# Hybrid GLA/Fourier diffusion layer: PSUM tiles for the chunk state updates, and the way the side generators advance the adaLN modulation work

A Trainium2 kernel in Tile, reviewed for correctness before it was run.

## The reference

~~~python
import jax, jax.numpy as jnp
from jax import lax
import numpy as np
D_MODEL = 2048
BATCH = 1
SEQ = 128
DEPTH = 1
DEC_BATCH = 1
DEC_SEQ = 256
PAST_LEN = 128
GRID_W = 64
GLA_HEADS = 4
GLA_DK = 128
GLA_DV = 256
GLA_KEY_WIDTH = GLA_HEADS * GLA_DK
GLA_VAL_WIDTH = GLA_HEADS * GLA_DV
GLA_RANK = 16
GLA_TAU = 16.0
FOURIER_GROUPS = 4
FOURIER_GROUP_DIM = 256
FOURIER_WIDTH = FOURIER_GROUPS * FOURIER_GROUP_DIM
IN_COLS = 2 * GLA_KEY_WIDTH + 2 * GLA_VAL_WIDTH + 2 * GLA_RANK + FOURIER_WIDTH
FFN_HIDDEN = ((8 * D_MODEL + 3 * 256 - 1) // (3 * 256)) * 256
N_MOD = 6
EPS = 1e-6
kernel_name = "hybrid_gla_fnet_diffusion_step"
def rmsnorm(x, g):
    xf = x.astype(jnp.float32)
    y = xf * lax.rsqrt(jnp.mean(xf * xf, axis=-1, keepdims=True) + EPS)
    return (y * g.astype(jnp.float32)).astype(x.dtype)
def gla_chunked(q, k, v, log_a, s0, n_chunks):
    bsz, nh, t, dk = q.shape
    dv = v.shape[-1]
    c = t // n_chunks
    qc = q.reshape(bsz, nh, n_chunks, c, dk)
    kc = k.reshape(bsz, nh, n_chunks, c, dk)
    vc = v.reshape(bsz, nh, n_chunks, c, dv)
    lc = log_a.reshape(bsz, nh, n_chunks, c, dk)
    b = jnp.cumsum(lc, axis=3)
    total = b[:, :, :, -1:, :]
    q_in = qc * jnp.exp(b)
    k_in = kc * jnp.exp(-b)
    k_out = kc * jnp.exp(total - b)
    mask = jnp.tril(jnp.ones((c, c), dtype=bool))
    att = jnp.where(mask, jnp.einsum('bhnid,bhnjd->bhnij', q_in, k_in), 0.0)
    o_intra = jnp.einsum('bhnij,bhnjv->bhniv', att, vc)
    decay = jnp.exp(total[:, :, :, 0, :])
    def step(state, xs):
        qi, ko, vi, dec = xs
        o = jnp.einsum('bhid,bhdv->bhiv', qi, state)
        state = state * dec[..., None] + jnp.einsum('bhid,bhiv->bhdv', ko, vi)
        return state, o
    xs = (jnp.moveaxis(q_in, 2, 0), jnp.moveaxis(k_out, 2, 0),
          jnp.moveaxis(vc, 2, 0), jnp.moveaxis(decay, 2, 0))
    s_fin, o_inter = lax.scan(step, s0, xs)
    o = o_intra + jnp.moveaxis(o_inter, 0, 2)
    return o.reshape(bsz, nh, t, dv), s_fin
def mixer(h, s0_f, s0_b, n_chunks, lw):
    bsz, t, _ = h.shape
    proj = h @ lw['w_in']
    splits = np.cumsum([GLA_KEY_WIDTH, GLA_KEY_WIDTH, GLA_VAL_WIDTH, GLA_VAL_WIDTH,
                        GLA_RANK, GLA_RANK]).tolist()
    q, k, v, g, lr_f, lr_b, fo = jnp.split(proj, splits, axis=-1)
    def heads(z, d):
        return z.astype(jnp.float32).reshape(bsz, t, GLA_HEADS, d).transpose(0, 2, 1, 3)
    qh = heads(q, GLA_DK) * (GLA_DK ** -0.5)
    kh = heads(k, GLA_DK)
    vh = heads(v, GLA_DV)
    la_f = heads(jax.nn.log_sigmoid((lr_f @ lw['w_a2_fwd'] + lw['b_a_fwd']).astype(jnp.float32)) / GLA_TAU, GLA_DK)
    la_b = heads(jax.nn.log_sigmoid((lr_b @ lw['w_a2_bwd'] + lw['b_a_bwd']).astype(jnp.float32)) / GLA_TAU, GLA_DK)
    o_f, s_f = gla_chunked(qh, kh, vh, la_f, s0_f.astype(jnp.float32), n_chunks)
    flip = lambda z: jnp.flip(z, axis=2)
    o_b, s_b = gla_chunked(flip(qh), flip(kh), flip(vh), flip(la_b), s0_b.astype(jnp.float32), n_chunks)
    o = o_f + flip(o_b)
    o = o * lax.rsqrt(jnp.mean(o * o, axis=-1, keepdims=True) + EPS)
    o = o * lw['gla_out_norm'].astype(jnp.float32)[None, :, None, :]
    o = o.transpose(0, 2, 1, 3).reshape(bsz, t, GLA_VAL_WIDTH)
    o = (o * jax.nn.silu(g.astype(jnp.float32))).astype(h.dtype)
    fg = fo.astype(jnp.float32).reshape(bsz, t, FOURIER_GROUPS, FOURIER_GROUP_DIM)
    f = jnp.fft.fft2(fg, axes=(1, 3), norm='ortho').real
    f = f.reshape(bsz, t, FOURIER_WIDTH).astype(h.dtype)
    gates = jax.nn.sigmoid(h @ lw['w_gate'] + lw['b_gate'])
    g_a, g_b = jnp.split(gates, 2, axis=-1)
    merged = g_a * (o @ lw['w_br_gla']) + g_b * (f @ lw['w_br_four'])
    return merged @ lw['w_out'], s_f, s_b
def layer(x, cond, s0_f, s0_b, n_chunks, lw):
    mod = jax.nn.silu(cond) @ lw['w_ada'] + lw['b_ada']
    sh1, sc1, ga1, sh2, sc2, ga2 = [m[:, None, :] for m in jnp.split(mod, N_MOD, axis=-1)]
    h = rmsnorm(x, lw['norm_pre_mix']) * (1.0 + sc1) + sh1
    m, s_f, s_b = mixer(h, s0_f, s0_b, n_chunks, lw)
    x = x + ga1 * rmsnorm(m, lw['norm_post_mix'])
    h = rmsnorm(x, lw['norm_pre_ffn']) * (1.0 + sc2) + sh2
    ff = (jax.nn.silu(h @ lw['w_ffn_gate']) * (h @ lw['w_ffn_up'])) @ lw['w_ffn_down']
    x = x + ga2 * rmsnorm(ff, lw['norm_post_ffn'])
    return x, s_f, s_b
def setup_inputs(seed: int = 0) -> dict:
    key = jax.random.key(seed)
    ks = jax.random.split(key, 32)
    f32 = jnp.float32
    nrm = lambda i, shape, s: (jax.random.normal(ks[i], shape, f32) * s)
    gain = lambda i, shape: 1.0 + 0.05 * jax.random.normal(ks[i], shape, f32)
    st_shape = (DEC_BATCH, DEPTH, GLA_HEADS, GLA_DK, GLA_DV)
    return {
        'x_prompt': nrm(0, (BATCH, SEQ, D_MODEL), 1.0),
        'x_sample': nrm(1, (DEC_BATCH, DEC_SEQ, D_MODEL), 1.0),
        'state_gla_fwd': nrm(2, st_shape, 1.0),
        'state_gla_bwd': nrm(3, st_shape, 1.0),
        'c': nrm(4, (DEC_BATCH, D_MODEL), 1.0),
        'c_ctx': nrm(5, (D_MODEL,), 1.0),
        'w_ada': nrm(6, (DEPTH, D_MODEL, N_MOD * D_MODEL), D_MODEL ** -0.5),
        'b_ada': nrm(7, (DEPTH, N_MOD * D_MODEL), 0.02),
        'norm_pre_mix': gain(8, (DEPTH, D_MODEL)),
        'norm_post_mix': gain(9, (DEPTH, D_MODEL)),
        'norm_pre_ffn': gain(10, (DEPTH, D_MODEL)),
        'norm_post_ffn': gain(11, (DEPTH, D_MODEL)),
        'w_in': nrm(12, (DEPTH, D_MODEL, IN_COLS), D_MODEL ** -0.5),
        'w_a2_fwd': nrm(13, (DEPTH, GLA_RANK, GLA_KEY_WIDTH), GLA_RANK ** -0.5),
        'b_a_fwd': nrm(14, (DEPTH, GLA_KEY_WIDTH), 0.1),
        'w_a2_bwd': nrm(15, (DEPTH, GLA_RANK, GLA_KEY_WIDTH), GLA_RANK ** -0.5),
        'b_a_bwd': nrm(16, (DEPTH, GLA_KEY_WIDTH), 0.1),
        'gla_out_norm': gain(17, (DEPTH, GLA_HEADS, GLA_DV)),
        'w_br_gla': nrm(18, (DEPTH, GLA_VAL_WIDTH, D_MODEL), GLA_VAL_WIDTH ** -0.5),
        'w_br_four': nrm(19, (DEPTH, FOURIER_WIDTH, D_MODEL), FOURIER_WIDTH ** -0.5),
        'w_gate': nrm(20, (DEPTH, D_MODEL, 2 * D_MODEL), D_MODEL ** -0.5),
        'b_gate': nrm(21, (DEPTH, 2 * D_MODEL), 0.02),
        'w_out': nrm(22, (DEPTH, D_MODEL, D_MODEL), D_MODEL ** -0.5),
        'w_ffn_gate': nrm(23, (DEPTH, D_MODEL, FFN_HIDDEN), D_MODEL ** -0.5),
        'w_ffn_up': nrm(24, (DEPTH, D_MODEL, FFN_HIDDEN), D_MODEL ** -0.5),
        'w_ffn_down': nrm(25, (DEPTH, FFN_HIDDEN, D_MODEL), FFN_HIDDEN ** -0.5),
    }
def reference(x_prompt, x_sample, state_gla_fwd, state_gla_bwd, c, c_ctx, w_ada, b_ada,
              norm_pre_mix, norm_post_mix, norm_pre_ffn, norm_post_ffn, w_in,
              w_a2_fwd, b_a_fwd, w_a2_bwd, b_a_bwd, gla_out_norm, w_br_gla, w_br_four,
              w_gate, b_gate, w_out, w_ffn_gate, w_ffn_up, w_ffn_down):
    ctx_chunks = x_prompt.shape[1] // GRID_W
    rows = x_sample.shape[1] // GRID_W
    bp = x_prompt.shape[0]
    zero_state = jnp.zeros((bp, GLA_HEADS, GLA_DK, GLA_DV), jnp.float32)
    cond_ctx = c_ctx[None, :]
    xp, xs = x_prompt, x_sample
    new_f, new_b = [], []
    for l in range(DEPTH):
        lw = dict(w_ada=w_ada[l], b_ada=b_ada[l], norm_pre_mix=norm_pre_mix[l],
                  norm_post_mix=norm_post_mix[l], norm_pre_ffn=norm_pre_ffn[l],
                  norm_post_ffn=norm_post_ffn[l], w_in=w_in[l], w_a2_fwd=w_a2_fwd[l],
                  b_a_fwd=b_a_fwd[l], w_a2_bwd=w_a2_bwd[l], b_a_bwd=b_a_bwd[l],
                  gla_out_norm=gla_out_norm[l], w_br_gla=w_br_gla[l], w_br_four=w_br_four[l],
                  w_gate=w_gate[l], b_gate=b_gate[l], w_out=w_out[l],
                  w_ffn_gate=w_ffn_gate[l], w_ffn_up=w_ffn_up[l], w_ffn_down=w_ffn_down[l])
        xp, s_f, s_b = layer(xp, cond_ctx, zero_state, zero_state, ctx_chunks, lw)
        new_f.append(s_f)
        new_b.append(s_b)
        xs, _, _ = layer(xs, c, state_gla_fwd[:, l], state_gla_bwd[:, l], rows, lw)
    new_state_gla_fwd = jnp.stack(new_f, axis=1)
    new_state_gla_bwd = jnp.stack(new_b, axis=1)
    return (xp, xs, new_state_gla_fwd, new_state_gla_bwd)
_drawn_inputs = setup_inputs
def setup_inputs(seed=0):
    import zlib
    import numpy as np
    out = dict(_drawn_inputs(seed))
    spreads = {}
    factors = {'state_gla_fwd': 6.813, 'state_gla_bwd': 6.951, 'gla_out_norm': 3.031, 'b_gate': 8.0}
    for name, (base, spread) in spreads.items():
        noise = np.random.default_rng([zlib.crc32(name.encode()), seed]).standard_normal(out[name].shape)
        drawn = base * np.exp(spread * noise) if base else spread * noise
        out[name] = __import__('jax').numpy.asarray(drawn.astype(out[name].dtype))
    for name, factor in factors.items():
        out[name] = (out[name] * factor).astype(out[name].dtype)
    return out
~~~

## The kernel before

This version failed with a data race:

~~~text
PsumBankConflict: PSUM bank conflict (core 0): PE WRITE(dl_1891) and the earlier PE WRITE(dl_1891) both use PSUM bank 5, partitions 0-31, and nothing orders them: the earlier instruction is PE instruction #1149 and engine PE is only synchronized with PE instructions through #1132. PSUM collision: two Tensor Engine matmuls from different row tiles (stationary operands at SBUF partitions 0 and 64, tiling mode 64x128) write the same PSUM bank quadrant (partitions 0-127 and 0-127) without ordering. The PE array runs different row tiles of one tiling mode concurrently; on trn2 this is NRT error 1004 (PSUM_COLLISION) at 4 or more fp32 columns per matmul and silently wrong sums at 1-2 columns. Order the two with a semaphore wait, or put them on different banks. (neuron-cc's scheduler fences such pairs, in a pass concourse does not run; Tile serializes the accesses to each PSUM bank.)
Prior Instruction I-1892 :  PE Matmult out=[dt.float32@dl_1891_set:[[512, 128], [1, 256]]] in=[dt.float32@vrow_86_set:[[3072, 64], [1, 256]], dt.float32@ko_1762_set:[[384, 64], [1, 128]]] start_tensor_calc=True stop_tensor_calc=True tile_size=(64, 128) tile_position=(0, 0) 
Current Instruction I-1893 :  PE Matmult out=[dt.float32@dl_1891_set+256:[[512, 128], [1, 256]]] in=[dt.float32@vrow_86_set+196608:[[3072, 64], [1, 256]], dt.float32@ko_1762_set+24576:[[384, 64], [1, 128]]] start_tensor_calc=True stop_tensor_calc=True tile_size=(64, 128) tile_position=(64, 0)  update:S[PE_49]+=2
~~~

~~~python
import math
from contextlib import ExitStack
import numpy as np
import concourse.bass as bass
import concourse.tile as tile
from concourse import mybir
from concourse._compat import with_exitstack
from concourse.masks import make_identity
F32 = mybir.dt.float32
F32R = mybir.dt.float32r
U32 = mybir.dt.uint32
AF = mybir.ActivationFunctionType
ALU = mybir.AluOpType
PSUM = bass.MemoryType.PSUM
DRAM = bass.MemoryType.DRAM
P = 128
D = 2048
KT = D // P
TC = 128
TL = 256
T = TC + TL
CH = 64
NH = 4
DK = 128
DV = 256
TAU = 16.0
EPS = 1e-6
FF = 5632
FT = FF // P
FC = 4
NFC = FT // FC
G = 1024
C_TRI = 0
C_MASK = 512
C_SELS = 640
C_SELR = C_SELS + 2
C_CSR = C_SELR + 64
C_CT = C_CSR + 768
C_LT = C_CT + 384
NC = C_LT + 3 * 512
def _constants():
    c = np.zeros((P, NC), np.float32)
    j = np.arange(P)[:, None]
    i = np.arange(P)[None, :]
    same = (j // CH) == (i // CH)
    c[:, 0:128] = (same & (j <= i)) / TAU
    c[:, 128:256] = (same & (j >= i)) / TAU
    c[:, 256:384] = (same & (j > i)) / TAU
    c[:, 384:512] = (same & (j < i)) / TAU
    jc, ic = j % CH, np.arange(CH)[None, :]
    c[:, C_MASK : C_MASK + CH] = jc <= ic
    c[:, C_MASK + CH : C_MASK + 2 * CH] = jc >= ic
    r = np.arange(P)
    for k in range(2):
        c[:, C_SELS + k] = (r % 32) == k
        c[:, C_SELR + 32 * k + k] = 1.0
    ch = np.arange(256)[:, None]
    jj = np.arange(128)[None, :]
    cos = np.cos(2 * np.pi * ((ch * jj) % 256) / 256.0)
    sin = np.sin(2 * np.pi * ((ch * jj) % 256) / 256.0)
    cos2 = cos.copy()
    cos2[:, 0:1] = np.cos(np.pi * ch)
    csr = np.concatenate([cos, cos2, sin], 1)
    c[:, C_CSR : C_CSR + 768] = csr.reshape(2, P, 384).transpose(1, 0, 2).reshape(P, 768)
    for base, n in ((C_CT, TC), (C_LT, TL)):
        t = np.arange(n)
        ang = 2 * np.pi * (np.outer(t, t) % n) / n
        sc = 1.0 / math.sqrt(n * 256)
        for k, m in enumerate((np.cos(ang) * sc, np.sin(ang) * sc, -np.sin(ang) * sc)):
            kk = n // P
            w = kk * n
            c[:, base + k * w : base + (k + 1) * w] = m.reshape(kk, P, n).transpose(1, 0, 2).reshape(P, w)
    return c
@with_exitstack
def tile_step(ctx: ExitStack, tc: tile.TileContext, a, o):
    nc = tc.nc
    PE, ACT, DVE, POOL, SP = nc.tensor, nc.scalar, nc.vector, nc.gpsimd, nc.sync
    ctx.enter_context(nc.allow_non_contiguous_dma(reason="small column loads"))
    const = ctx.enter_context(tc.tile_pool(name="const", bufs=1))
    actp = ctx.enter_context(tc.tile_pool(name="actp", bufs=1))
    wp = ctx.enter_context(tc.tile_pool(name="wp", bufs=4))
    dram = ctx.enter_context(tc.tile_pool(name="dram", bufs=1, space=DRAM))
    cond = const.tile([P, KT, 2], F32, name="cond")
    SP.dma_start(cond, a["cond"])
    spad = const.tile([P, KT, 32], F32, name="spad")
    POOL.memset(spad, 0.0)
    cols = const.tile([P, 6, KT], F32, name="cols_b")
    norms = const.tile([P, 4, KT], F32, name="norms")
    bgate = const.tile([P, 32], F32, name="bgate")
    gnorm = const.tile([P, 8], F32, name="gnorm")
    eps_t = const.tile([P, 1], F32, name="eps_t")
    ones = const.tile([P, P], F32, name="ones")
    POOL.memset(eps_t, EPS)
    POOL.memset(ones, 1.0)
    ident = const.tile([P, P], F32, name="ident")
    make_identity(nc, ident)
    A = {}
    def alloc_A():
        return (
            actp.tile([P, KT, T], F32R, tag="A_hi", name="A_hi"),
            actp.tile([P, KT, T], F32R, tag="A_lo", name="A_lo"),
        )
    hT = alloc_A()
    def prep(src):
        raw = wp.tile([P, G], F32, tag="raw", name="raw", bufs=2)
        hi = wp.tile([P, G], F32R, tag="whi", name="whi")
        lo = wp.tile([P, G], F32R, tag="wlo", name="wlo")
        SP.dma_start(raw, src)
        ACT.copy(hi, raw)
        DVE.tensor_sub(lo, raw, hi.bitcast(F32))
        return hi, lo
    def gemm(dst, w, x, kts, n=P, n0=0, k0=0, first=True, last=True):
        for k in range(kts):
            for j, (wi, xi) in enumerate(((0, 0), (0, 1), (1, 0))):
                PE.matmul(
                    dst, w[wi][:, k * n + n0 : k * n + n0 + P], x[xi][:, k0 + k, :],
                    start=first and k == 0 and j == 0, stop=last and k == kts - 1 and j == 2,
                )
    AHEAD = 3
    def paced(gen, rate):
        due = 0.0
        while True:
            due += rate
            while due >= 1.0:
                due -= 1.0
                if next(gen, 1) is not None:
                    return
            yield
    def run(units, side=None):
        srcs = [g for u in units for g in u[0]]
        ready = [prep(g) for g in srcs[:AHEAD]]
        nxt = [len(ready)]
        def feed():
            if side is not None:
                next(side, None)
            if nxt[0] < len(srcs):
                ready.append(prep(srcs[nxt[0]]))
                nxt[0] += 1
        for gs, body in units:
            body(lambda: ready.pop(0), feed)
    def proj(pool, x, dst):
        def body(take, feed):
            p = pool.tile([P, T], F32, tag="mm", name="pmm")
            for g in range(2):
                gemm(p, take(), x, 8, k0=8 * g, first=g == 0, last=g == 1)
                feed()
            dst(p)
        body.dst = dst
        return body
    def two(w, i):
        return [w[i, 0], w[i, 1]]
    def add_sq(pool, total, src, first):
        if first:
            ACT.activation(total, src, AF.Square)
            return
        sq = pool.tile([P, T], F32, tag="sq", name="sq")
        ACT.activation(sq, src, AF.Square)
        DVE.tensor_add(total, total, sq)
    def tok_sum(dst, src):
        for t in range(3):
            PE.matmul(dst[:, t : t + 1], src[:, t * P : (t + 1) * P], ones[:, 0:1], start=True, stop=True)
    def rsqrt(dst, src, scale):
        ACT.activation(dst, src, AF.Sqrt, bias=eps_t[:, 0:1], scale=scale)
        DVE.reciprocal(dst, dst)
    def rows(pool, dst, r):
        dg = pool.tile([P, T], F32, tag="diag", name="diag", bufs=1)
        for t in range(3):
            DVE.tensor_scalar_mul(dg[:, t * P : (t + 1) * P], ident, r[:, t : t + 1])
        PE.matmul(dst, ones, dg, start=True, stop=True)
    msx = const.tile([P, 3], F32, name="msx")
    vrow = actp.tile([P, 3, 1024], F32, tag="B_hi", name="vrow")
    mods = const.tile([P, 6, KT, 2], F32, name="mods")
    with ExitStack() as s:
        pa = s.enter_context(tc.tile_pool(name="pa", bufs=1))
        pb = s.enter_context(tc.tile_pool(name="pb", bufs=2))
        ps = s.enter_context(tc.tile_pool(name="psA", bufs=1, space=PSUM))
        cst = pa.tile([P, 66], F32, name="cstA")
        SP.dma_start(cst, a["consts"][:, C_SELS : C_SELS + 66])
        SP.dma_start(cols, a["b_ada"])
        slabs = {}
        def load_slab(kb):
            slabs[kb] = pb.tile([P, KT, 256], F32, tag="slab", name="slab", bufs=3)
            SP.dma_start(slabs[kb], a["w_ada1"][kb])
        load_slab(0)
        xn2 = (
            actp.tile([P, 8, T], F32, tag="C_hi", name="xn0"), actp.tile([P, 8, T], F32, tag="C_lo", name="xn1"),
        )
        xn = lambda k: xn2[k // 8][:, k % 8, :]
        for q in range(4):
            SP.dma_start(
                xn2[q // 2][:, 4 * (q % 2) : 4 * (q % 2) + 4, :], a["xT"][:, 4 * q : 4 * q + 4, :],
            )
        SP.dma_start(norms, a["norms"])
        SP.dma_start(bgate, a["b_gate"])
        SP.dma_start(gnorm, a["gnorm"])
        ACT.activation(spad[:, :, 0:2], cond, AF.Silu)
        bsc1 = const.tile([P, 2, KT], F32, name="bsc1")
        DVE.tensor_scalar_add(bsc1[:, 0, :], cols[:, 1, :], 1.0)
        DVE.tensor_scalar_add(bsc1[:, 1, :], cols[:, 4, :], 1.0)
        pv = [ps.tile([P, 512], F32, name=f"pv{i}") for i in range(6)]
        pgv = ps.tile([P, 2, 256], F32, name="pgv")
        pmod = ps.tile([P, 2, 4], F32, name="pmod")
        qs = pa.tile([P, T], F32, name="qsA")
        for k in range(KT):
            add_sq(pb, qs, xn(k), k == 0)
        tok_sum(pmod[:, 0, 0:3], qs)
        DVE.tensor_scalar_mul(msx, pmod[:, 0, 0:3], 1.0 / D)
        r0 = pa.tile([P, 3], F32, name="r0")
        rsqrt(r0, msx, 1.0)
        rows(pb, pv[5][:, 0:T], r0)
        rstd = pa.tile([P, T], F32, name="rstdA")
        ACT.copy(rstd, pv[5][:, 0:T])
        def vprod(kb, w):
            js = ((0, w[0]), (0, w[1]), (1, w[0]))
            tg = [(t, g) for t in range(3) for g in range(2)]
            if kb < KT - 1:
                order = [(j, t, g) for j in range(3) for t, g in tg]
            else:
                order = [(j, t, g) for t, g in tg for j in range(3)]
            for j, t, g in order:
                x_, w_ = js[j]
                PE.matmul(
                    pv[2 * t + g], hT[x_][:, kb, t * P : (t + 1) * P], w_[:, g * 512 : (g + 1) * 512],
                    start=kb == 0 and j == 0, stop=kb == KT - 1 and j == 2,
                )
        prev = None
        for kb in range(KT):
            if kb:
                load_slab(kb)
            slab = slabs.pop(kb)
            wv = prep(a["w_v"][kb])
            for k in range(KT):
                q = 32 * (k % 4)
                PE.matmul(
                    pgv[q : q + 32, kb % 2, :], spad[:, k, :], slab[:, k, :], start=k < 4, stop=k >= KT - 4,
                )
            ev = pb.tile([P, 256], F32, tag="ev", name="ev")
            ACT.copy(ev, pgv[:, kb % 2, :])
            pm = pmod[:, kb % 2, :]
            for m in range(2):
                PE.matmul(
                    pm[:, 2 * m : 2 * m + 2], ev[:, m * P : (m + 1) * P], cst[:, 0:2], start=True, stop=True,
                )
            DVE.tensor_scalar_add(mods[:, 0, kb, :], pm[:, 0:2], cols[:, 0, kb : kb + 1])
            DVE.tensor_scalar(
                mods[:, 1, kb, :], pm[:, 2:4], bsc1[:, 0, kb : kb + 1], norms[:, 0, kb : kb + 1],
                op0=ALU.add, op1=ALU.mult,
            )
            hx = pb.tile([P, T], F32, tag="hx", name="hx")
            DVE.tensor_mul(hx, xn(kb), rstd)
            hf = pb.tile([P, T], F32, tag="hf", name="hf")
            for lo, hi, c in ((0, TC, 0), (TC, T, 1)):
                DVE.tensor_scalar(
                    hf[:, lo:hi], hx[:, lo:hi], mods[:, 1, kb, c : c + 1], mods[:, 0, kb, c : c + 1],
                    op0=ALU.mult, op1=ALU.add,
                )
            ACT.copy(hT[0][:, kb, :], hf)
            DVE.tensor_sub(hT[1][:, kb, :], hf, hT[0][:, kb, :].bitcast(F32))
            if prev is not None:
                vprod(kb - 1, prev)
            prev = wv
        vprod(KT - 1, prev)
        for t in range(3):
            for g in range(2):
                (DVE.tensor_copy if g else ACT.copy)(vrow[:, t, g * 512 : (g + 1) * 512], pv[2 * t + g])
    selr = const.tile([P, 64], F32, name="selr")
    SP.dma_start(selr, a["consts"][:, C_SELR : C_SELR + 64])
    adap = ctx.enter_context(tc.tile_pool(name="adap", bufs=1))
    psa = {}
    def ada_rest(todo):
        for m in todo:
            for half in range(2):
                acc = adap.tile([P, 2, 1024], F32, tag="adacc", name="adacc")
                for k in range(KT):
                    w = adap.tile([P, 1024], F32, tag="adaw", name="adaw", bufs=2)
                    SP.dma_start(w, a["w_ada"][m - 2, half, k])
                    for c in range(2):
                        if k == 0:
                            DVE.tensor_scalar_mul(acc[:, c, :], w, spad[:, k, c : c + 1])
                        else:
                            DVE.scalar_tensor_tensor(
                                acc[:, c, :], w, spad[:, k, c : c + 1], acc[:, c, :], op0=ALU.mult, op1=ALU.add,
                            )
                    yield
                pr = psa["p"].tile([P, 256], F32, tag="side", name="pr")
                for c in range(2):
                    for j in range(4):
                        PE.matmul(
                            pr[32 * j : 32 * j + 32, :], selr[:, 32 * c : 32 * c + 32],
                            acc[:, c, j * 256 : (j + 1) * 256], start=c == 0, stop=c == 1,
                        )
                ev = adap.tile([P, 256], F32, tag="adev", name="adev")
                ACT.copy(ev, pr)
                pt = psa["p"].tile([P, 2, P], F32, tag="side", name="ptm")
                for b in range(2):
                    PE.transpose(pt[:, b, :], ev[:, b * P : (b + 1) * P], ident)
                src = pt.rearrange("p b (j r) -> p j b r", r=32)
                mh = mods[:, m, 8 * half : 8 * half + 8, :]
                for c in range(2):
                    DVE.tensor_copy(mh[:, :, c].rearrange("p (j b) -> p j b", b=2), src[:, :, :, c])
                bc = lambda v: v[:, 8 * half : 8 * half + 8].unsqueeze(2).to_broadcast([P, 8, 2])
                DVE.tensor_add(mh, mh, bc(bsc1[:, 1, :] if m == 4 else cols[:, m, :]))
                w1 = {2: 1, 4: 2, 5: 3}.get(m)
                if w1 is not None:
                    DVE.tensor_mul(mh, mh, bc(norms[:, w1, :]))
    gates_d = dram.tile([32, P, T], F32, name="gates_d")
    with ExitStack() as s:
        pg = s.enter_context(tc.tile_pool(name="pg", bufs=1))
        psm = s.enter_context(tc.tile_pool(name="psmB", bufs=3, space=PSUM))
        pss = s.enter_context(tc.tile_pool(name="pssB", bufs=5, space=PSUM))
        cgt = actp.tile([P, 8, T], F32, tag="C_lo", name="cg")
        cg = cgt.rearrange("p a b -> p (a b)")[:, 0:768]
        SP.dma_start(cg, a["consts"][:, 0:768])
        tri = pg.tile([P, 512], F32R, name="tri")
        DVE.tensor_copy(tri, cg[:, 0:512])
        mask = pg.tile([P, 2, CH], U32, name="mask")
        DVE.tensor_copy(mask, cg[:, C_MASK : C_MASK + 2 * CH].rearrange("p (a b) -> p a b", a=2))
        a2 = cgt.rearrange("p a b -> p (a b)")[0:33, 768:1792]
        SP.dma_start(a2, a["a2"])
        qk = actp.tile([P, 8, T], F32, tag="B_lo", name="qk")
        qT, kT = qk[:, 0:4, :], qk[:, 4:8, :]
        lr = pg.tile([33, T], F32, name="lr")
        POOL.memset(lr[32:33, :], 1.0)
        on = actp.tile([P, 3, 1024], F32, tag="C_hi", name="on")
        ss = pg.tile([P, 3, 4], F32, name="ss")
        psa["p"] = pss
        ada = paced(ada_rest((2, 3, 4)), 0.65)
        def hf(c):
            return slice(64 * (c % 2), 64 * (c % 2) + 64)
        def gla():
            for h in range(NH):
                kr = pss.tile([P, 3, P], F32, tag="side", name="kr")
                for t in range(3):
                    PE.transpose(kr[:, t, :], kT[:, h, t * P : (t + 1) * P], ident)
                krs = pg.tile([P, 3, P], F32, tag="krs", name="krs")
                ACT.copy(krs, kr)
                yield
                qin, kout, atts, dec, ebs = [], [], [], [], []
                for d in range(2):
                    z = pss.tile([P, 3, P], F32, tag="side", name="z")
                    for t in range(3):
                        c0 = d * 512 + h * P
                        PE.matmul(
                            z[:, t, :], lr[0:33, t * P : (t + 1) * P], a2[0:33, c0 : c0 + P], start=True, stop=True,
                        )
                    la = pg.tile([P, 3, P], F32, tag="la", name="la")
                    ACT.activation(la, z, AF.Abs)
                    ACT.activation(la, la, AF.Exp, scale=-1.0)
                    ACT.activation(la, la, AF.Ln, bias=1.0)
                    DVE.scalar_tensor_tensor(la, z, 0.0, la, op0=ALU.min, op1=ALU.subtract)
                    lah = pg.tile([P, 3, P], F32R, tag="lah", name="lah")
                    lal = pg.tile([P, 3, P], F32R, tag="lal", name="lal")
                    ACT.copy(lah, la)
                    DVE.tensor_sub(lal, la, lah.bitcast(F32))
                    yield
                    bT = pss.tile([P, T], F32, tag="side", name="bT")
                    for t in range(3):
                        for j, l in enumerate((lah, lal)):
                            PE.matmul(
                                bT[:, t * P : (t + 1) * P], l[:, t, :], tri[:, d * P : (d + 1) * P],
                                start=j == 0, stop=j == 1,
                            )
                    sx = pss.tile([P, 3, P], F32, tag="side", name="sx")
                    for j, l in enumerate((lah, lal)):
                        PE.matmul(sx, tri[:, (2 + d) * P : (3 + d) * P], l, start=j == 0, stop=j == 1)
                    eb = pg.tile([P, T], F32, tag=f"eb{d}", name="eb")
                    ACT.activation(eb, bT, AF.Exp)
                    ki = pg.tile([P, T], F32, tag="ki", name="ki")
                    ACT.activation(ki, bT, AF.Exp, scale=-1.0)
                    ko = pg.tile([P, 3, P], F32, tag=f"ko{d}", name="ko")
                    ACT.activation(ko, sx, AF.Exp)
                    qi = pg.tile([P, T], F32, tag=f"qi{d}", name="qi")
                    DVE.scalar_tensor_tensor(qi, eb, DK**-0.5, qT[:, h, :], op0=ALU.mult, op1=ALU.mult)
                    DVE.tensor_mul(ki, ki, kT[:, h, :])
                    DVE.tensor_mul(ko, ko, krs)
                    yield
                    at = pss.tile([P, 3, CH], F32, tag="side", name="at")
                    for c in range(6):
                        cs = slice(c * CH, (c + 1) * CH)
                        PE.matmul(at[hf(c), c // 2, :], ki[:, cs], qi[:, cs], start=True, stop=True)
                    am = pg.tile([P, 3, CH], F32, tag=f"am{d}", name="am")
                    POOL.memset(am, 0.0)
                    DVE.copy_predicated(am, mask[:, d : d + 1, :].to_broadcast([P, 3, CH]), at)
                    ebs.append(eb)
                    qin.append(qi)
                    kout.append(ko)
                    atts.append(am)
                    yield
                DVE.tensor_add(atts[0], atts[0], atts[1])
                S = [{0: None}, {1: None}]
                for d in range(2):
                    pairs = ((0, 1), (2, 3), (4, 5))
                    if d:
                        pairs = ((1, 0), (5, 4), (3, 2))
                    for n, pair in enumerate(pairs):
                        t = pair[0] // 2
                        dl = pss.tile([P, 2, DV], F32, tag="side", name="dl")
                        used = pair[: 1 if n == 2 else 2]
                        for i, c in enumerate(used):
                            PE.matmul(
                                dl[:, i, :], kout[d][hf(c), t, :], vrow[hf(c), t, h * DV : (h + 1) * DV],
                                start=True, stop=True,
                            )
                        if n == 1:
                            c = pair[0]
                            S[d][c] = pg.tile([P, DV], F32, tag=f"S{d}{c}", name="S")
                            SP.dma_start(S[d][c], a["s0"][d, h])
                        for i, c in enumerate(used):
                            nxt = pair[1] if i == 0 else pairs[2][0] if n == 1 else "out"
                            new = pg.tile([P, DV], F32, tag=f"S{d}{nxt}", name="S")
                            if S[d][c] is None:
                                ACT.copy(new, dl[:, i, :])
                            else:
                                e0 = c * CH + (0 if d else CH - 1)
                                DVE.scalar_tensor_tensor(
                                    new, S[d][c], ebs[d][:, e0 : e0 + 1], dl[:, i, :], op0=ALU.mult, op1=ALU.add,
                                )
                            S[d][nxt] = new
                        yield
                    SP.dma_start(o["s"][d, h], S[d]["out"])
                for t in range(3):
                    po = pss.tile([P, DV], F32, tag="side", name="po")
                    cc = (2 * t, 2 * t + 1)
                    for c in cc:
                        PE.matmul(
                            po[hf(c), :], atts[0][hf(c), t, :], vrow[hf(c), t, h * DV : (h + 1) * DV],
                            start=True, stop=False,
                        )
                    todo = [(d, c) for d in range(2) for c in cc if S[d][c] is not None]
                    if t == 0:
                        todo = todo[::-1]
                    for n, (d, c) in enumerate(todo):
                        PE.matmul(
                            po[hf(c), :], qin[d][:, c * CH : (c + 1) * CH], S[d][c],
                            start=False, stop=n >= len(todo) - 2,
                        )
                    ACT.copy(on[:, t, h * DV : (h + 1) * DV], po)
                    junk = pg.tile([P, DV], F32, tag="junk", name="junk")
                    ACT.activation(junk, po, AF.Square, accum_out=ss[:, t, h : h + 1])
                    yield
            rs = pg.tile([P, 3, 4], F32, name="rs")
            ACT.activation(rs, ss, AF.Sqrt, bias=eps_t[:, 0:1], scale=1.0 / DV)
            DVE.reciprocal(rs, rs)
            for t in range(3):
                for h in range(NH):
                    z = on[:, t, h * DV : (h + 1) * DV]
                    DVE.tensor_scalar_mul(z, z, rs[:, t, h : h + 1])
                yield
        to = lambda dst: proj(psm, hT, dst)
        def keep(t, i):
            return lambda p: ACT.copy(t[:, i, :], p)
        def keep_lr(p):
            ACT.copy(lr[0:32, :], p[0:32, :])
        def gate(i):
            def f(p):
                g = pg.tile([P, T], F32, tag="gz", name="gz", bufs=2)
                ACT.activation(g, p, AF.Identity, bias=bgate[:, i : i + 1])
                SP.dma_start(gates_d[i], g)
            return f
        def gcol(i):
            def f(p):
                g = pg.tile([P, T], F32, tag="gs", name="gs", bufs=2)
                ACT.activation(g, p, AF.Silu)
                g2 = pg.tile([P, T], F32, tag="gs2", name="gs2", bufs=2)
                DVE.tensor_scalar_mul(g2, g, gnorm[:, i : i + 1])
                pt = pss.tile([P, T], F32, tag="side", name="pt")
                for t in range(3):
                    PE.transpose(pt[:, t * P : (t + 1) * P], on[:, t, i * P : (i + 1) * P], ident)
                og = pg.tile([P, T], F32, tag="og", name="og", bufs=2)
                DVE.tensor_mul(og, g2, pt)
                ACT.copy(oT[0][:, i, :], og)
                DVE.tensor_sub(oT[1][:, i, :], og, oT[0][:, i, :].bitcast(F32))
            return f
        win = lambda i: two(a["w_in"], i)
        run([(win(24), to(keep_lr))]
            + [(win(4 + i), to(keep(kT, i))) for i in range(4)]
            + [(win(i), to(keep(qT, i))) for i in range(4)])
        gl = gla()
        def side():
            while True:
                x = [next(g, 1) for g in (gl, gl, ada)]
                if x[0] is not None:
                    break
                yield
            yield from ada
        run([(two(a["w_gate"], i), to(gate(i))) for i in range(32)], side())
        for _ in gl:
            pass
        oT = (
            actp.tile([P, 8, T], F32R, tag="B_hi", name="o_hi"),
            actp.tile([P, 8, T], F32R, tag="B_lo", name="o_lo"),
        )
        run([(win(8 + i), to(gcol(i))) for i in range(8)], ada)
    fT = (
        actp.tile([P, 8, T], F32R, tag="C_hi", name="f_hi"),
        actp.tile([P, 8, T], F32R, tag="C_lo", name="f_lo"),
    )
    with ExitStack() as s:
        pc = s.enter_context(tc.tile_pool(name="pc", bufs=1))
        psm = s.enter_context(tc.tile_pool(name="psmC", bufs=3, space=PSUM))
        pss = s.enter_context(tc.tile_pool(name="pssC", bufs=4, space=PSUM))
        cd = pc.tile([P, NC - C_CSR], F32, name="cd")
        SP.dma_start(cd, a["consts"][:, C_CSR:NC])
        b0 = C_CSR
        foT = pc.tile([P, 8, T], F32, name="foT")
        def dft():
            for g in range(4):
                xc = pc.tile([P, 3, 384], F32, tag="xc", name="xc", bufs=1)
                for t in range(3):
                    px = pss.tile([P, 384], F32, tag="side", name="px")
                    for k in range(2):
                        PE.matmul(
                            px, foT[:, 2 * g + k, t * P : (t + 1) * P], cd[:, k * 384 : (k + 1) * 384],
                            start=k == 0, stop=k == 1,
                        )
                    ACT.copy(xc[:, t, :], px)
                    yield
                for blk in range(2):
                    pf = pss.tile([P, T], F32, tag="side", name="pf")
                    sgn = 2 if blk == 0 else 1
                    for lat, base, n in ((0, C_CT - b0, TC), (1, C_LT - b0, TL)):
                        kk = n // P
                        ops = [(k, 0, blk) for k in range(kk)] + [(k, sgn, 2) for k in range(kk)]
                        for q, (k, m, b) in enumerate(ops):
                            c0 = base + m * kk * n + k * n
                            PE.matmul(
                                pf[:, TC * lat : TC * lat + n], xc[:, lat + k, b * P : (b + 1) * P], cd[:, c0 : c0 + n],
                                start=q == 0, stop=q == len(ops) - 1,
                            )
                    i = 2 * g + blk
                    ACT.copy(fT[0][:, i, :], pf)
                    DVE.tensor_sub(fT[1][:, i, :], pf, fT[0][:, i, :].bitcast(F32))
                    yield
        psa["p"] = pss
        def gate_of(i):
            g = pc.tile([P, T], F32, tag="gate", name="gate", bufs=2)
            SP.dma_start(g, gates_d[i])
            ACT.activation(g, g, AF.Sigmoid)
            return g
        mA = {}
        def branch_a(i):
            def body(take, feed):
                g = gate_of(i)
                p = psm.tile([P, T], F32, tag="mm", name="pmm")
                gemm(p, take(), oT, 8)
                feed()
                mA[i] = pc.tile([P, T], F32, tag="mA", name="mA", bufs=8)
                DVE.tensor_mul(mA[i], g, p)
            return body
        mg = {}
        def branch_b(i):
            def body(take, feed):
                if not mg:
                    mg["T"] = alloc_A()
                m = mg["T"]
                g = gate_of(16 + i)
                p = psm.tile([P, T], F32, tag="mm", name="pmm")
                gemm(p, take(), fT, 8)
                feed()
                y = pc.tile([P, T], F32, tag="yb", name="yb", bufs=2)
                DVE.tensor_mul(y, g, p)
                DVE.tensor_add(y, y, mA[i])
                ACT.copy(m[0][:, i, :], y)
                DVE.tensor_sub(m[1][:, i, :], y, m[0][:, i, :].bitcast(F32))
            return body
        foc = lambda i: proj(psm, hT, lambda p: ACT.copy(foT[:, i, :], p))
        run([(two(a["w_in"], 16 + i), foc(i)) for i in range(8)], ada)
        LEAD = 7
        ga = lambda i: ([a["w_br_gla"][i]], branch_a(i))
        gb = lambda i: ([a["w_br_four"][i]], branch_b(i))
        df = dft()
        def side():
            while next(df, 1) is None:
                for _ in range(2):
                    next(df, None)
                next(ada, None)
                yield
            yield from ada
        run([ga(i) for i in range(LEAD)], side())
        for _ in df:
            pass
        rest = []
        for i in range(KT):
            rest.append(gb(i))
            if i + LEAD < KT:
                rest.append(ga(i + LEAD))
        run(rest, ada)
    mT = mg["T"]
    segs = ((0, TC, 0), (TC, T, 1))
    def halves(t):
        tl = [actp.tile([P, 8, T], F32, tag=f"{t}_{n}", name=f"{t}{n}") for n in ("hi", "lo")]
        return lambda k: tl[k // 8][:, k % 8, :], tl
    mg32, _ = halves("B")
    x1, x1t = halves("C")
    with ExitStack() as s:
        pe = s.enter_context(tc.tile_pool(name="pe", bufs=2))
        psm = s.enter_context(tc.tile_pool(name="psmD", bufs=3, space=PSUM))
        psd = s.enter_context(tc.tile_pool(name="psd", bufs=2, space=PSUM))
        pss = s.enter_context(tc.tile_pool(name="pssD", bufs=1, space=PSUM))
        psr = s.enter_context(tc.tile_pool(name="psr", bufs=2, space=PSUM))
        psa["p"] = pss
        for q in range(4):
            SP.dma_start(
                x1t[q // 2][:, 4 * (q % 2) : 4 * (q % 2) + 4, :], a["xT"][:, 4 * q : 4 * q + 4, :],
            )
        qs = [pe.tile([P, T], F32, tag=f"qs{n}", name="qs", bufs=1) for n in range(3)]
        def wout(i):
            def dst(p):
                with ExitStack() as hs:
                    if i >= KT - 2:
                        hs.enter_context(tc.high_priority(offset=200))
                    for lo, hi, c in segs:
                        ACT.mul(mg32(i)[:, lo:hi], p[:, lo:hi], mods[:, 2, i, c : c + 1])
                    add_sq(pe, qs[0], p, i == 0)
                    add_sq(pe, qs[2], mg32(i), i == 0)
                    if i == 0:
                        DVE.tensor_mul(qs[1], mg32(i), x1(i))
                    else:
                        pr = pe.tile([P, T], F32, tag="sg", name="pr")
                        DVE.tensor_mul(pr, mg32(i), x1(i))
                        DVE.tensor_add(qs[1], qs[1], pr)
            return dst
        def stats():
            pst = pss.tile([P, 16], F32, tag="side", name="pst")
            for n in range(3):
                tok_sum(pst[:, 4 * n : 4 * n + 3], qs[n])
            r = pe.tile([P, 2, 3], F32, name="r12", bufs=1)
            rsqrt(r[:, 0, :], pst[:, 0:3], 1.0 / D)
            rr = pe.tile([P, 2, T], F32, tag="rr", name="rr", bufs=1)
            prow = psr.tile([P, T], F32, tag="prow", name="prow")
            rows(pe, prow, r[:, 0, :])
            ACT.copy(rr[:, 0, :], prow)
            u = pe.tile([P, 2, 3], F32, name="u12", bufs=1)
            DVE.scalar_tensor_tensor(u[:, 0, :], pst[:, 8:11], 0.5, r[:, 0, :], op0=ALU.mult, op1=ALU.mult)
            DVE.tensor_add(u[:, 0, :], u[:, 0, :], pst[:, 4:7])
            DVE.scalar_tensor_tensor(u[:, 1, :], u[:, 0, :], 2.0 / D, r[:, 0, :], op0=ALU.mult, op1=ALU.mult)
            DVE.tensor_add(u[:, 1, :], u[:, 1, :], msx)
            rsqrt(r[:, 1, :], u[:, 1, :], 1.0)
            prow = psr.tile([P, T], F32, tag="prow", name="prow")
            rows(pe, prow, r[:, 1, :])
            ACT.copy(rr[:, 1, :], prow)
            return rr
        def chain(k, rr, h2):
            t1 = pe.tile([P, T], F32, tag="t1", name="t1", bufs=3)
            (DVE if k in (0, 5, 10) else POOL).tensor_mul(t1, mg32(k), rr[:, 0, :])
            DVE.tensor_add(x1(k), t1, x1(k))
            z = pe.tile([P, T], F32, tag="hf", name="z", bufs=3)
            for lo, hi, c in segs:
                DVE.scalar_tensor_tensor(
                    z[:, lo:hi], x1(k)[:, lo:hi], mods[:, 4, k, c : c + 1], rr[:, 1, lo:hi], op0=ALU.mult, op1=ALU.mult,
                )
                ACT.activation(h2[0][:, k, lo:hi], z[:, lo:hi], AF.Identity, bias=mods[:, 3, k, c : c + 1])
            for lo, hi, c in segs:
                DVE.scalar_tensor_tensor(
                    h2[1][:, k, lo:hi], z[:, lo:hi], mods[:, 3, k, c : c + 1], h2[0][:, k, lo:hi].bitcast(F32),
                    op0=ALU.add, op1=ALU.subtract,
                )
        wunits = [(two(a["w_out"], i), proj(psm, mT, wout(i))) for i in range(KT)]
        units = []
        B = {}
        h2 = []
        def gu_units(c, st):
            def gate_dst(p):
                sg = pe.tile([P, T], F32, tag="sg", name="sg")
                ACT.activation(sg, p, AF.Silu)
                st["sg"] = sg
            def up_dst(j):
                def dst(p):
                    if "h" not in st:
                        st["h"] = (
                            pe.tile([P, FC, T], F32R, tag="hid_hi", name="hid_hi"),
                            pe.tile([P, FC, T], F32R, tag="hid_lo", name="hid_lo"),
                        )
                    hf = pe.tile([P, T], F32, tag="hf", name="hfE", bufs=3)
                    DVE.tensor_mul(hf, st["sg"], p)
                    hh, hl = st["h"]
                    ACT.copy(hh[:, j, :], hf)
                    DVE.tensor_sub(hl[:, j, :], hf, hh[:, j, :].bitcast(F32))
                return dst
            out = []
            for j in range(FC):
                f = c * FC + j
                out.append((two(a["w_g"], f), proj(psm, h2, gate_dst)))
                out.append((two(a["w_u"], f), proj(psm, h2, up_dst(j))))
            return out
        def down_units(c, st):
            def body_of(i):
                def body(take, feed):
                    w = take()
                    for q in range(2):
                        p = psd.tile([P, T], F32, tag="dn", name="pdn")
                        gemm(p, w, st["h"], FC, n=2 * P, n0=q * P)
                        k = 2 * i + q
                        if not B:
                            B["acc"], _ = halves("B")
                        acc = B["acc"]
                        if c == 0:
                            ACT.copy(acc(k), p)
                        elif c < NFC - 1:
                            DVE.tensor_add(acc(k), acc(k), p)
                        else:
                            f = pe.tile([P, T], F32, tag="hf", name="ff", bufs=3)
                            DVE.tensor_add(f, acc(k), p)
                            if k == 0:
                                B["qs"] = pe.tile([P, T], F32, tag="qs0", name="qsE", bufs=1)
                            add_sq(pe, B["qs"], f, k == 0)
                            for lo, hi, cd in segs:
                                ACT.mul(acc(k)[:, lo:hi], f[:, lo:hi], mods[:, 5, k, cd : cd + 1])
                    feed()
                return body
            return [([a["w_d"][c, i]], body_of(i)) for i in range(8)]
        sts = [{} for _ in range(NFC)]
        for c in range(NFC + 1):
            if c < NFC:
                units += gu_units(c, sts[c])
            if c > 0:
                units += down_units(c - 1, sts[c - 1])
        head = units[:3]
        def first_body(take, feed):
            with tc.high_priority(offset=150):
                rr = stats()
            h2.extend(alloc_A())
            ps3 = [psm.tile([P, T], F32, tag="mm", name="pmm") for _ in head]
            for g in range(2):
                for k in range(8):
                    chain(8 * g + k, rr, h2)
                for p in ps3:
                    gemm(p, take(), h2, 8, k0=8 * g, first=g == 0, last=g == 1)
                    feed()
            for p, u in zip(ps3, head):
                u[1].dst(p)
        def side():
            yield from ada
            yield from paced(ada_rest((5,)), 0.16)
        sd = side()
        run(wunits + [([u[0][g] for g in range(2) for u in head], first_body)] + units[3:], sd)
        for _ in sd:
            pass
        acc = B["acc"]
        pst = pss.tile([P, 4], F32, tag="side", name="pstE")
        tok_sum(pst[:, 0:3], B["qs"])
        r3 = pe.tile([P, 3], F32, name="r3", bufs=1)
        rsqrt(r3, pst[:, 0:3], 1.0 / D)
        prow = psr.tile([P, T], F32, tag="prow", name="prowE")
        rows(pe, prow, r3)
        rr = pe.tile([P, T], F32, tag="rr", name="rrE", bufs=1)
        ACT.copy(rr, prow)
        for k2 in range(KT // 2):
            eng, tag = (POOL, "t1") if k2 in (1, 4, 6) else (DVE, "hf")
            for k in (2 * k2, 2 * k2 + 1):
                y = pe.tile([P, T], F32, tag=tag, name="yE", bufs=3)
                eng.tensor_mul(y, acc(k), rr)
                eng.tensor_add(x1(k), x1(k), y)
            k = 2 * k2
            SP.dma_start(o["yT"][:, k : k + 2, :], x1t[k // 8][:, k % 8 : k % 8 + 2, :])
def _tiles(w, n=P):
    k, m = w.shape
    kg = G // n
    return w.reshape(k // (P * kg), kg, P, m // n, n).transpose(3, 0, 2, 1, 4).reshape(m // n, -1, P, G)
def kernel(**inputs):
    import concourse.bacc as _bacc
    import concourse.tile as _tile
    from concourse import mybir as _mybir
    from concourse.bass_utils import run_bass_kernel_spmd as _run
    x = {k: np.asarray(v) for k, v in inputs.items()}
    d = {}
    xx = np.concatenate([x["x_prompt"][0], x["x_sample"][0]], 0)
    d["xT"] = xx.T.reshape(KT, P, T).transpose(1, 0, 2)
    d["cond"] = np.stack([x["c_ctx"], x["c"][0]]).reshape(2, KT, P).transpose(2, 1, 0)
    wa = x["w_ada"][0]
    d["w_ada"] = wa[:, 2 * D :].reshape(KT, P, 4, 2, 1024).transpose(2, 3, 0, 1, 4)
    d["w_ada1"] = wa[:, : 2 * D].reshape(KT, P, 2, KT, P).transpose(3, 1, 0, 2, 4).reshape(KT, P, KT, 2 * P)
    d["b_ada"] = x["b_ada"][0].reshape(6, KT, P).transpose(2, 0, 1)
    d["norms"] = np.stack(
        [x[n][0] for n in ("norm_pre_mix", "norm_post_mix", "norm_pre_ffn", "norm_post_ffn")]
    ).reshape(4, KT, P).transpose(2, 0, 1)
    d["b_gate"] = x["b_gate"][0].reshape(32, P).T
    d["gnorm"] = x["gla_out_norm"][0].reshape(8, P).T
    wi = x["w_in"][0]
    d["w_v"] = wi[:, 1024:2048].reshape(KT, P, 1024)
    lr = np.zeros((D, P), np.float32)
    lr[:, :32] = wi[:, 3072:3104]
    d["w_in"] = _tiles(np.concatenate([wi[:, :1024], wi[:, 2048:3072], wi[:, 3104:], lr], 1))
    a2 = np.zeros((33, 1024), np.float32)
    a2[0:16, :512] = x["w_a2_fwd"][0]
    a2[16:32, 512:] = x["w_a2_bwd"][0]
    a2[32, :512] = x["b_a_fwd"][0]
    a2[32, 512:] = x["b_a_bwd"][0]
    d["a2"] = a2
    d["w_gate"] = _tiles(x["w_gate"][0])
    d["w_br_gla"] = _tiles(x["w_br_gla"][0])[:, 0]
    order = np.concatenate([np.arange(128), [128], np.arange(255, 128, -1)])
    order = (np.arange(4)[:, None] * 256 + order[None]).ravel()
    d["w_br_four"] = _tiles(x["w_br_four"][0][order])[:, 0]
    d["w_out"] = _tiles(x["w_out"][0])
    d["w_g"] = _tiles(x["w_ffn_gate"][0])
    d["w_u"] = _tiles(x["w_ffn_up"][0])
    d["w_d"] = _tiles(x["w_ffn_down"][0], 2 * P).transpose(1, 0, 2, 3)
    d["s0"] = np.stack([x["state_gla_fwd"][0, 0], x["state_gla_bwd"][0, 0]])
    d["consts"] = _constants()
    nc = _bacc.Bacc("TRN2", target_bir_lowering=False, num_devices=1)
    arrays, args, outs = {}, {}, {}
    for n, v in d.items():
        v = np.ascontiguousarray(v)
        arrays[f"in_{n}"] = v
        args[n] = nc.dram_tensor(f"in_{n}", v.shape, _mybir.dt.from_np(v.dtype), kind="ExternalInput").ap()
    for n, shape in (("yT", (P, KT, T)), ("s", (2, NH, DK, DV))):
        outs[n] = nc.dram_tensor(f"out_{n}", shape, F32, kind="ExternalOutput").ap()
    with _tile.TileContext(nc) as tc:
        tile_step(tc, args, outs)
    r = _run(nc, [arrays], core_ids=[0]).results[0]
    y = r["out_yT"].transpose(2, 1, 0).reshape(T, D)
    return (
        np.ascontiguousarray(y[:TC])[None],
        np.ascontiguousarray(y[TC:])[None],
        np.ascontiguousarray(r["out_s"][0])[None, None],
        np.ascontiguousarray(r["out_s"][1])[None, None],
    )
~~~

## The change

The kernel runs one layer over 128 prompt and 256 sample tokens, with gated linear attention, the Fourier branch and the remaining modulation projections woven between the large weight GEMMs. This version gives each chunk's K-transposed-V product its own PSUM tile, so the two 64-row matmuls of a pair land in different banks. The side generators now advance the shared `ada` generator with `next` rather than delegating to it, so it survives the end of each `run` and carries on in the next phase.

~~~diff
--- before.py
+++ after.py
@@ -393,13 +393,13 @@
                     if d:
                         pairs = ((1, 0), (5, 4), (3, 2))
                     for n, pair in enumerate(pairs):
                         t = pair[0] // 2
-                        dl = pss.tile([P, 2, DV], F32, tag="side", name="dl")
+                        dl = [pss.tile([P, DV], F32, tag="side", name="dl") for _ in range(1 if n == 2 else 2)]
                         used = pair[: 1 if n == 2 else 2]
                         for i, c in enumerate(used):
                             PE.matmul(
-                                dl[:, i, :], kout[d][hf(c), t, :], vrow[hf(c), t, h * DV : (h + 1) * DV],
+                                dl[i], kout[d][hf(c), t, :], vrow[hf(c), t, h * DV : (h + 1) * DV],
                                 start=True, stop=True,
                             )
                         if n == 1:
                             c = pair[0]
@@ -408,13 +408,13 @@
                         for i, c in enumerate(used):
                             nxt = pair[1] if i == 0 else pairs[2][0] if n == 1 else "out"
                             new = pg.tile([P, DV], F32, tag=f"S{d}{nxt}", name="S")
                             if S[d][c] is None:
-                                ACT.copy(new, dl[:, i, :])
+                                ACT.copy(new, dl[i])
                             else:
                                 e0 = c * CH + (0 if d else CH - 1)
                                 DVE.scalar_tensor_tensor(
-                                    new, S[d][c], ebs[d][:, e0 : e0 + 1], dl[:, i, :], op0=ALU.mult, op1=ALU.add,
+                                    new, S[d][c], ebs[d][:, e0 : e0 + 1], dl[i], op0=ALU.mult, op1=ALU.add,
                                 )
                             S[d][nxt] = new
                         yield
                     SP.dma_start(o["s"][d, h], S[d]["out"])
@@ -481,9 +481,10 @@
                 x = [next(g, 1) for g in (gl, gl, ada)]
                 if x[0] is not None:
                     break
                 yield
-            yield from ada
+            while next(ada, 1) is None:
+                yield
         run([(two(a["w_gate"], i), to(gate(i))) for i in range(32)], side())
         for _ in gl:
             pass
         oT = (
@@ -574,9 +575,10 @@
                 for _ in range(2):
                     next(df, None)
                 next(ada, None)
                 yield
-            yield from ada
+            while next(ada, 1) is None:
+                yield
         run([ga(i) for i in range(LEAD)], side())
         for _ in df:
             pass
         rest = []
@@ -729,9 +731,10 @@
                     feed()
             for p, u in zip(ps3, head):
                 u[1].dst(p)
         def side():
-            yield from ada
+            while next(ada, 1) is None:
+                yield
             yield from paced(ada_rest((5,)), 0.16)
         sd = side()
         run(wunits + [([u[0][g] for g in range(2) for u in head], first_body)] + units[3:], sd)
         for _ in sd:
~~~

## The check

The check is the build for the chip, then a run in the instruction-level simulator with its race detector on. The run must end, and the outputs must be finite and agree with the reference within bounds. The ways it can end:

A. it passes
B. a data race: two accesses to the same memory (SBUF, PSUM or DRAM) that nothing orders, a PSUM bank conflict among them
C. a semaphore race: a wait that different increments can meet, or an increment or clear that is not ordered with a wait and can change what the wait sees
D. deadlock or hang: instructions wait on each other for ever, whether the build finds the cycle, the simulator stops, or the run times out
E. NaN or inf turns up in an output or on the way
F. wrong values: finite, but they differ from the reference by more than the check allows
G. a read of memory that was never written or still holds another tile's data, or an access out of bounds
H. the build refuses the kernel: no space, an operand or instruction that the hardware rules do not allow, or a check of the builder such as low-precision accumulation
I. the chip stops the program with an error

## The review, before the run

**State updates (`dl`).** The reported conflict was two 64x128-mode matmuls, row tiles 0 and 64, writing one bank.
- `dl` is now a list of one or two `[P, DV]` tiles. PSUM tiles are padded to a bank, so `dl[0]` and `dl[1]` are in different banks.
- `used` has the same length as the list: 2, 2, 1. Every tile is read once, by `ACT.copy(new, dl[i])` or the `scalar_tensor_tensor`.
- A later writer of the slot waits for that reader, which waited for the matmul. That also orders a `z` tile (K=33, row tile 0, same mode) reusing a bank that row tile 64 wrote.

**Other partial-row matmuls.**
- `z` always sits at row 0.
- `po` uses K=64 at rows 0 and 64, but writes `po[hf(c), :]`, partitions 0-63 and 64-127, so the quadrants are disjoint.
- The following `qin` matmuls have K=128 (mode 128x64) and accumulate into the same quadrants. For odd chunks the stationary start partition goes from 64 to 0, but the tiling mode changes too. The reported rule concerns row tiles of one mode. This place deserves the least trust.
- `at`, `pgv` and `pr` use K=128 and differ only in column tile.

**Accumulation bits.** Each `po` half starts its own quadrants, and each half's last product has `stop`. The first-half and second-half groups of `pf` run one after the other in their bank. `pr` starts each quadrant once.

**Slots.** `pssB` has 5 `side` buffers. No side tile is held across a `yield`; at most two are live in code order (`bT`/`sx`, or the `dl` pair). PSUM totals are 3+5, 3+4 and 3+2+1+2 banks. With one `side` buffer in phase D, `pr` is copied to `ev` before `ptm` is written, and `pst` does not overlap either. Code order is therefore feasible.

**Generator lifetime.** With `yield from ada`, dropping the suspended side generator closes `ada`. `while next(ada, 1) is None: yield` does not. `gl` and `df` are also advanced by `next` and drained afterwards. The phase D `sd` keeps its `yield from`, but it is held and drained.

**Counts for `ada_rest((2, 3, 4))`.** It needs 3·2·16+1 = 97 steps, about 150 calls at rate 0.65.
- Calls before phase D: 64+1 in the gate run, 16 in gcol, 16 in foc, 7 leading, 25 in the rest, 129 in all.
- The `w_out` units give 32 more, so it ends near their 21st feed, before `first_body` reads mods 3 and 4.
- Mods 2 ends near call 51, in phase B, before `wout`.
- Mods 5 needs 33 steps, about 207 calls at 0.16. It ends near feed 228 of 296; its first reader is near feed 289.
- `psa["p"]` is replaced before each phase's first call, so no closed pool is used.

**`ada_rest` layout.** Column `c` of each 32-wide `selr` block selects row `32*j+c`. After the transpose, `(j b)` gives tile `2j+b`. All 128 rows of `pr` are written, unused ones with zeros, so `ev` and `pt` hold no unwritten bytes.

**State indices.** Forward gives 0→1→out, s0 at 2→3→4→5. Backward gives 1→0→out, s0 at 5→4→3→2. Every key read by `todo` exists. `e0` takes the last column forward and the first backward, which is the chunk total.

**SBUF reuse.** `o_lo` follows `qk`, `f_hi` follows `on`, `mg["T"]` follows `hT`, and `acc` follows `mg32`; each old tile's last read comes first. In code order `mA` holds at most 7 of 8.

**Numerics.** In the weight GEMMs, hi/lo splits use three products. Masks, Fourier row order and scale, and the expanded second norm match the reference. No DVE operation takes two PSUM tensors.

A 0.80, B 0.07, C 0.01, D 0.03, E 0.01, F 0.04, G 0.02, H 0.01, I 0.01

Forecast: A

## The result

The version passed the check.

## Why

**The `dl` banks.** The earlier run decides this place. There, one tile `dl` of `[P, 2, DV]` filled one 2 KiB bank. The matmuls with stationary operands at SBUF partitions 0 and 64, tiling mode 64x128, both wrote partitions 0-127 of it with nothing ordering them.

The new line allocates `[pss.tile([P, DV], F32, tag="side", name="dl") for _ in range(1 if n == 2 else 2)]`. Each PSUM tile is padded to a bank, so two live tiles hold two banks. The row tiles may still run together, but no longer on one bank.

Reuse of a slot is ordered through the reader. `ACT.copy(new, dl[i])` or the `scalar_tensor_tensor` waits for its matmul, and the slot's next writer waits for that reader. The small slip is the earlier form: two row tiles sharing one tile.

**Slots.** `pssB` has five `side` buffers, and every side tile is consumed before the generator yields. The pair of `dl` tiles needs two at once in code order, as `bT` and `sx` already did. PSUM totals are 8, 7 and 8 banks in phases B, C and D.

**`po`.** The two `atts` matmuls come from row tiles 0 and 64 and write one bank, but `po[hf(c), :]` puts them in different quadrants. The `qin` products that follow use K=128, so the tiling mode changes. The earlier version stopped in `dl`, and in each head `po` comes after `dl`. The pass therefore gives the only evidence shown for `po`, and the simulator accepts it.

**The `ada` generator.** In the gate run `gl` yields 16 times per head plus 3, 67 in all. At two steps per call, the side generator leaves its first loop on call 35 and sits in the `ada` loop when `run` returns. Under `yield from ada`, dropping it there would have closed `ada` after about 65·0.65 = 42 steps. Modulation 2 needs 33 steps and the first half of modulation 3 needs 49. So `mods` 3 and 4 would never have been written, and `chain` reads both (not run: the earlier run stopped at the race). `while next(ada, 1) is None: yield` leaves `ada` suspended and usable.

The other two edits change little by count. In phase C, `df` yields 20 times and is advanced three per call. The seven feeds of `run([ga(i) for i in range(LEAD)], side())` end before the new loop is reached. In phase D, `sd` is held and drained.

**Pacing.** The 97 steps need about 150 calls at 0.65. Before `first_body` there are 129 + 32 = 161, so the margin is about 11 calls. Three feeds inside `first_body` come before `chain` reaches tiles 8 to 15, so 164 calls precede the first read of the second half of `mods` 4. At a rate of 0.59 only 96 steps would fit in them, and that half would still be unwritten when `chain` reads it (not run). Modulation 5 ends near feed 228, and its first reader is near feed 289.

**Not settled.** No run shows the `dl` change without the generator change, so the need for the latter rests on counting. The bounds and the size of the remaining error are not shown. SBUF space was not counted by hand; the build accepted it.

## On a chip

The pass leaves open whether the two `atts` matmuls, from row tiles 0 and 64 into different quadrants of one `po` bank, run clean on silicon. The Trainium skill's PSUM page measures the collision per bank and quadrant, yet also quotes vendor guidance that different row tiles may not access one bank at the same time. Nothing shown is a chip run of this kernel.

## The review in hindsight

The forecast was right. Two steps decided it. One was that "`dl[0]` and `dl[1]` are in different banks", with reuse ordered through the reader. The other was the call count that places the end of `ada` near the 21st `w_out` feed, before `first_body`.

The review named `po` as the least trusted place, and its reasons (disjoint quadrants, then another tiling mode) match the pass.

There is one real gap. The review says that dropping a suspended side generator closes `ada`, but, phase D apart, not at which site this can happen. Counting `df` (20 yields, three per call, seven calls) shows that the phase C loop is never entered. In phase D `sd` is held and drained. Only the phase B edit changes what is computed. Saying so would have shown that the earlier version had a second fault behind its race: `mods` 3 and 4 left unwritten.

## What to carry to other kernels

When K=64 matmuls start at SBUF partitions 0 and 64, check which PSUM bank and quadrants each one writes. Disjoint columns of one bank do not separate them; the tool's message names two remedies, a semaphore wait between them or different banks.

When one Python generator builds instructions across several phases, find where each wrapper may be dropped while suspended in a `yield from`, since that closes the inner generator. Then count calls times rate against the steps needed before the first reader. After fixing a first failure, look for faults that it kept from being reached.
